# A change to a kernel

A Trainium2 kernel in raw Bass. Each change is traced through the code before it is run; then its result is given, and at the end why.

## The inputs

From the reference program:

~~~python
D_MODEL = 1024
BATCH = 1
SEQ = 512
DEPTH = 1
MEM_TOKENS = 256
D_FF = 2816
NORM_EPS = 1e-6
GDN_HEADS = 4
GDN_HEAD_DIM = 128
GDN_WIDTH = GDN_HEADS * GDN_HEAD_DIM
GDN_CONV = 4
GDN_CHUNK = 64
MOBA_HEADS = 4
MOBA_HEAD_DIM = 64
MOBA_WIDTH = MOBA_HEADS * MOBA_HEAD_DIM
MOBA_BLOCK = 256
MOBA_TOPK = 3
MOBA_Q_BLOCK = 128
MEM_HEADS = 4
MEM_HEAD_DIM = 64
MEM_WIDTH = MEM_HEADS * MEM_HEAD_DIM
D_MIX = GDN_WIDTH + MOBA_WIDTH + MEM_WIDTH
IN_SPLITS = (GDN_WIDTH, GDN_WIDTH, GDN_WIDTH, GDN_WIDTH, GDN_HEADS, GDN_HEADS,
             MOBA_WIDTH, MOBA_WIDTH, MOBA_WIDTH, MEM_WIDTH)
kernel_name = "hymba_gdn_moba_macaron_layer"
_drawn_inputs = setup_inputs
def setup_inputs(seed: int = 0) -> dict:
    key = jax.random.key(seed)
    ks = jax.random.split(key, 24)
    f32 = jnp.float32
    L = DEPTH
    d_in = sum(IN_SPLITS)
    def dense(k, fan_in, fan_out):
        return jax.random.normal(k, (L, fan_in, fan_out), f32) * fan_in ** -0.5
    def gain(k, n):
        return 1.0 + 0.02 * jax.random.normal(k, (L, n), f32)
    dt = jnp.exp(jax.random.uniform(ks[8], (L, GDN_HEADS), f32, math.log(1e-3), math.log(1e-1)))
    return {
        "x": jax.random.normal(ks[0], (BATCH, SEQ, D_MODEL), f32),
        "mem": jax.random.normal(ks[1], (BATCH, MEM_TOKENS, D_MODEL), f32),
        "ffn1_norm": gain(ks[2], D_MODEL),
        "ffn1_w_gate": dense(ks[3], D_MODEL, D_FF),
        "ffn1_w_up": dense(ks[4], D_MODEL, D_FF),
        "ffn1_w_down": dense(ks[5], D_FF, D_MODEL),
        "mix_norm": gain(ks[6], D_MODEL),
        "w_in": dense(ks[7], D_MODEL, d_in),
        "gdn_conv_w": jax.random.normal(ks[9], (L, GDN_CONV, 3 * GDN_WIDTH), f32) * GDN_CONV ** -0.5,
        "gdn_a_log": jnp.log(jax.random.uniform(ks[10], (L, GDN_HEADS), f32, 1.0, 16.0)),
        "gdn_dt_bias": dt + jnp.log(-jnp.expm1(-dt)),
        "gdn_out_norm": gain(ks[11], GDN_HEAD_DIM),
        "moba_q_norm": gain(ks[12], MOBA_HEAD_DIM),
        "moba_k_norm": gain(ks[13], MOBA_HEAD_DIM),
        "mem_norm": gain(ks[14], D_MODEL),
        "w_mem_kv": dense(ks[15], D_MODEL, 2 * MEM_WIDTH),
        "mem_q_norm": gain(ks[16], MEM_HEAD_DIM),
        "mem_k_norm": gain(ks[17], MEM_HEAD_DIM),
        "w_out": dense(ks[18], D_MIX, D_MODEL),
        "ffn2_norm": gain(ks[19], D_MODEL),
        "ffn2_w_gate": dense(ks[20], D_MODEL, D_FF),
        "ffn2_w_up": dense(ks[21], D_MODEL, D_FF),
        "ffn2_w_down": dense(ks[22], D_FF, D_MODEL),
    }
def setup_inputs(seed=0):
    import zlib
    import numpy as np
    out = dict(_drawn_inputs(seed))
    spreads = {}
    factors = {'ffn1_norm': 5.773,
     'mix_norm': 4.022,
     'gdn_out_norm': 20.352,
     'moba_q_norm': 196.241,
     'moba_k_norm': 144.86,
     'mem_norm': 32.981,
     'mem_q_norm': 27.458,
     'mem_k_norm': 33.616,
     'ffn2_norm': 34.517}
    for name, (base, spread) in spreads.items():
        noise = np.random.default_rng([zlib.crc32(name.encode()), seed]).standard_normal(out[name].shape)
        drawn = base * np.exp(spread * noise) if base else spread * noise
        out[name] = __import__('jax').numpy.asarray(drawn.astype(out[name].dtype))
    for name, factor in factors.items():
        out[name] = (out[name] * factor).astype(out[name].dtype)
    return out
~~~

## The kernel

This version passes the check below. Parts that the changes do not touch are left out, as marked.

~~~python
from contextlib import ExitStack
import concourse.bass as bass
from concourse import mybir
F32 = mybir.dt.float32
F32R = mybir.dt.float32r
ALU = mybir.AluOpType
ACT = mybir.ActivationFunctionType
AX = mybir.AxisListType
P = 128
T = 512
NC_ = T // P
D = 1024
KD = D // P
M = 256
# ... lines 15 to 23 left out
PIECES = [0, 2, 4, 6, 8]
NP = len(PIECES) - 1
# ... lines 26 to 34 left out
HALF = T // 2
# ... lines 36 to 46 left out
C_ID, C_UP, C_ONE, C_NEG, C_LEV = 0, P, 2 * P, 3 * P, 4 * P
# ... lines 48 to 58 left out
def build(nc, stream, fast_stream, x_in, mem_in, ab_in, small_in, const_in, out):
    with ExitStack() as ctx:
# ... lines 61 to 64 left out
        def place(name, shape, dt=F32, at=None):
            size = 4
            for n in shape[1:]:
                size *= n
            if at is None:
                at = cursor[0]
                cursor[0] += (size + 31) // 32 * 32
            return nc.alloc_sbuf_tensor_at(name, shape, dt, offset=at), at, at + (size + 31) // 32 * 32
        def operand(name, at):
            hi, _, low_at = place(f"{name}_hi", [P, K2, HALF], F32R, at=at)
            lo, _, _ = place(f"{name}_lo", [P, K2, HALF], F32R, at=low_at)
            total, _, _ = place(f"{name}_sum", [P, K2, HALF], at=low_at)
            return hi, lo, total
        def sem(name):
            return ctx.enter_context(nc.semaphore(name))
        x, _, _ = place("x", [P, KD, T])
        ahi, a_hi0, _ = place("ahi", [P, KD, T], F32R)
        alo, a_lo0, _ = place("alo", [P, KD, T], F32R)
        raw, _, _ = place("raw", [P, RAW, 2048])
        whi, whi_at, _ = place("whi", [P, RING, 2048], F32R)
        wlo, wlo_at, _ = place("wlo", [P, RING, 2048], F32R)
        rbc, _, _ = place("rbc", [P, T])
        cst, _, _ = place("cst", [P, C_N])
        small, _, _ = place("small", [P, S_N])
        rtm, _, _ = place("rtm", [P, 3, NC_])
        rmem, _, _ = place("rmem", [P, 2, MC])
        msq_, _, _ = place("stat_mean", [P, 48])
        root, _, _ = place("stat_root", [P, 48])
        newt, _, _ = place("stat_newton", [P, 48])
        inv0, _, _ = place("stat_inv", [P, 48])
        rqk, _, _ = place("rqk", [P, 8, NC_])
        ratt, _, _ = place("ratt", [P, 6, NC_, 2])
        rmk, _, _ = place("rmk", [P, MC, H])
        gain_qk, _, _ = place("gain_qk", [P, 2])
        gates, _, _ = place("gates", [P, 16, 16])
        rowmax, _, _ = place("rowmax", [P, 4])
        negmax, _, _ = place("negmax", [P, 4])
        rowsum, _, _ = place("rowsum", [P, 4])
        rowinv, _, _ = place("rowinv", [P, 4])
        cursor[0] = (cursor[0] + 255) // 256 * 256
        mid = cursor[0]
        qkv, _, _ = place("qkv", [P, 12, T])
        z, z_at, _ = place("z", [P, H, T])
        mq, _, _ = place("mq", [P, 2, T])
        mk, _, _ = place("mk", [P, 2, T])
        cq, cq_at, _ = place("cq", [P, 2, T])
        mv, _, _ = place("mv", [P, NC_, M])
        ck, _, _ = place("ck", [P, 2, M])
        cv, _, _ = place("cv", [P, MC, M])
        kt, kt_at, _ = place("kt", [P, NC_, H, P])
        pt, pt_at, _ = place("pt", [P, NC_, H, P])
        xt, xt_at, _ = place("xt", [P, NC_, H, P])
        dec, dec_at, _ = place("dec", [P, H, P])
        at_, at_at, _ = place("at", [P, 2, H, P])
        abr, _, _ = place("abr", [P, MV], at=dec_at)
        abhi, _, nxt = place("abhi", [P, MV], F32R, at=at_at)
        ablo, _, _ = place("ablo", [P, MV], F32R, at=nxt)
        _, spare, _ = place("spare", [P, T])
        top = cursor[0]
        assert top <= base + arena_bytes - 600, (top, base + arena_bytes)
        cin, _, nxt = place("cin", [P, 2, T + 4], at=kt_at)
        sqk, _, _ = place("sqk", [P, 4, T], at=xt_at)
        sqa, _, _ = place("sqa", [P, 4, T], at=z_at)
# ... lines 128 to 135 left out
        mem_ptr, _, _ = place("mem_ptr", [P, 2, MC, P], at=xt_at + two)
        decs = [dec, dec, dec, place("dec3", [P, H, P], at=whi_at + slot + two)[0]]
        prob = [place(f"prob{i}", [P, T], at=a_hi0 + i * one)[0] for i in range(4)]
        ptr = [place(f"ptr{i}", [P, 2, NC_, P], at=wlo_at + slot + i * two)[0] for i in range(2)]
        rsb, _, nxt = place("rsb", [P, H, P], at=a_lo0)
        vsb, _, nxt = place("vsb", [P, H, P], at=nxt)
        state, _, _ = place("state", [P, 2, H, P], at=nxt)
        gbuf, _, nxt = place("gbuf", [P, 2, T], at=mid)
        hhi, _, nxt = place("hhi", [P, 4, T], F32R, at=nxt)
        hlo, _, nxt2 = place("hlo", [P, 4, T], F32R, at=nxt)
        sqx, _, _ = place("sqx", [P, KD, T], at=z_at)
        memx, _, nxt = place("memx", [P, KD, M], at=kt_at)
        memhi, _, nxt = place("memhi", [P, KD, M], F32R, at=nxt)
        memlo, _, nxt = place("memlo", [P, KD, M], F32R, at=nxt)
        memsq, _, _ = place("memsq", [P, KD, M], at=cq_at)
        warm, _, _ = place("warm", [P, T], F32R, at=mid)
        msum, _, _ = place("msum", [P, M], at=at_at + 3 * M * 4)
        p6_at = nxt2
        mksq, _, nxt2 = place("mksq", [P, 2, M], at=nxt2)
        ck_rows, _, _ = place("ck_rows", [P, MC, M], at=spare)
        assert nxt2 <= z_at
# ... lines 157 to 163 stand in the diff
        assert nxt2 <= z_at
        EIGHT = 2 * K2 * HALF * 4
        t_at = [[z_at, z_at + EIGHT, z_at + 2 * EIGHT, a_hi0, a_hi0 + EIGHT, a_lo0, a_lo0 + EIGHT],
                [a_lo0, a_lo0 + EIGHT, cq_at, kt_at, kt_at + EIGHT, z_at, z_at + EIGHT]]
        tt = [[operand(f"t{j}_ffn{f}", t_at[f][j]) for j in range(7)] for f in range(2)]
# ... lines 169 to 173 left out
        psum = [ctx.enter_context(nc.psum_tensor(f"bank{i}", [P, T], F32)) for i in range(8)]
        ident, upper = cst[:, C_ID:C_ID + P], cst[:, C_UP:C_UP + P]
        ones, negmask = cst[:, C_ONE:C_ONE + P], cst[:, C_NEG:C_NEG + P]
# ... lines 177 to 181 left out
        def heads(bank):
            return psum[bank][:, :].rearrange("p (h t) -> p h t", h=H)
        def pairs_of(bank):
            return psum[bank][:, :].rearrange("p (j h t) -> p j h t", j=2, h=H)
# ... lines 186 to 194 left out
        def step(bank):
            return psum[bank][:, M:T].rearrange("p (j q t) -> p j q t", j=2, q=2)
# ... lines 197 to 230 left out
        def gcol(n, h, c):
            return gates[:, n, h * NC_ + c:h * NC_ + c + 1]
        cst_in, masks_in, small_sem, ab_sem, out_done = (
            sem(n) for n in ("cst_in", "masks_in", "small_sem", "ab_sem", "out_done"))
        mem_sems = [sem(f"mem_in{i}") for i in range(2)]
        w0_in = [sem(f"w0_in{i}") for i in range(NP - 1)]
        half_in = [sem(f"half_in{i}") for i in range(3)]
        warm_ready = sem("warm_ready")
        piece_hi, piece_lo = sem("piece_hi"), sem("piece_lo")
        gain_ready, cv_raw = sem("gain_ready"), sem("cv_raw")
        x_sem = [sem(f"x_in{i}") for i in range(NP)]
        raw_in = [sem(f"raw_in{i}") for i in range(RAW)]
        w_hi, w_lo, w_used = sem("w_hi"), sem("w_lo"), sem("w_used")
# ... lines 244 to 250 left out
        dve_chain = sem("dve_chain")
# ... lines 252 to 257 left out
        mean_ready, root_ready = sem("mean_ready"), sem("root_ready")
        a_hi, a_lo, sq_ready, stat_done = sem("a_hi"), sem("a_lo"), sem("sq_ready"), sem("stat_done")
        rtm_ready, rbc_ps, r_ready = sem("rtm_ready"), sem("rbc_ps"), sem("r_ready")
# ... lines 261 to 279 left out
        sum_ready = sem("sum_ready")
# ... lines 281 to 302 left out
        STAT_BANKS = [(6, 7), (4, 5), (4, 5)]
        R_BANKS = [7, 5]
# ... lines 305 to 307 left out
        SCORE_BANKS, TURN_BANKS = (2, 3), (7, 0)
# ... lines 309 to 311 left out
        NM = 2 * NC_
# ... lines 313 to 318 left out
        def _(sp):
# ... lines 320 to 323 left out
            for i in range(NP):
                k0, k1 = PIECES[i], PIECES[i + 1]
                part(0, 256 * k0, 256 * k1, w0_in[i] if i < NP - 1 else raw_in[0])
                sp.dma_start(x[:, k0:k1, :], x_in[:, k0:k1, :]).then_inc(x_sem[i], 16)
# ... lines 328 to 331 left out
            sp.wait_ge(w_lo, 1)
            part(2, 0, 1024, half_in[1])
            part(2, 1024, 2048, raw_in[0])
            sp.dma_start(cst[:, 0:C_LEV], const_in[:, 0:C_LEV]).then_inc(cst_in, 16)
            sp.dma_start(cst[:, C_SEL:C_N], const_in[:, C_SEL:C_N]).then_inc(cst_in, 16)
            sp.wait_ge(w_lo, 2)
# ... lines 338 to 348 left out
            def ffn_units(f):
                for i in range(FAST):
                    for g in range(2):
                        if i == 0:
                            sp.wait_ge(w_lo, U_SECOND[f] + 5 + g)
# ... lines 354 to 366 left out
            for u in range(EARLY, U_IN):
                sp.wait_ge(w_lo, u + 1 - RAW)
                unit(u)
            ffn_units(0)
            for u in range(U_IN, UNITS):
                if u < U_IN + RAW:
                    sp.wait_ge(f_lo, POOLED * (FAST - 1) + (11, 14)[u % RAW])
                else:
                    sp.wait_ge(w_lo, u + 1 - RAW)
# ... lines 376 to 382 left out
        def _(pool):
            def split(u):
                pool.wait_ge(w_hi, u + 1)
                parts = 2 if U_SECOND[0] <= u < U_IN or u >= U_FFN[1] else 1
                for c0 in range(0, 2048, 2048 // parts):
                    c1 = c0 + 2048 // parts
                    ins = nc.gpsimd.tensor_tensor(wlo[:, u % RING, c0:c1], raw[:, u % RAW, c0:c1],
                                                  whi[:, u % RING, c0:c1].bitcast(F32), ALU.subtract)
                ins.then_inc(w_lo, 1)
            nc.gpsimd.memset(warm[:].bitcast(F32), 0.0).then_inc(warm_ready, 1)
            pool.wait_ge(w_lo, EARLY)
            def piece_low(f, i, q):
                g = (0, 0, 0, 0, 1, 1, 1, 1, 0, 0, 0, 1, 1, 1)[q]
                src, at = (("raw", 3), ("sum", 0), ("sum", 1), ("sum", 2), ("raw", 3), ("sum", 0), ("sum", 1), ("sum", 2),
                           ("raw", 0), ("raw", 1), ("sum", 3), ("raw", 0), ("raw", 1), ("sum", 3))[q]
# ... lines 398 to 400 left out
                for ring_at, n in places(pos, 1):
                    nc.gpsimd.tensor_tensor(in_ring(wlo, ring_at, n), whole[:, PIECE * at:PIECE * (at + 1)],
                                            in_ring(whi, ring_at, n).bitcast(F32), ALU.subtract).then_inc(f_lo, 1)
            def ffn_low(f):
                for i in range(FAST):
                    for q in range(POOLED):
                        piece_low(f, i, q)
                        if i == 0 and q == 3:
                            pool.wait_ge(t_hi, 7 * f + T_2 + 1)
                            pool.wait_ge(t_sum, 4 * f + 4)
                            nc.gpsimd.tensor_tensor(tt[f][T_2][1][:], t_source(f, T_2), tt[f][T_2][0][:].bitcast(F32),
                                                    ALU.subtract).then_inc(t2_lo, 1)
            def last_down_low(f):
                pool.wait_ge(f_hi, (BODY * FAST + 4) * (f + 1))
                (ring_at, n), = places(LAST_DOWN, 4)
                nc.gpsimd.tensor_tensor(in_ring(wlo, ring_at, n), raw_down[f][:], in_ring(whi, ring_at, n).bitcast(F32),
                                        ALU.subtract).then_inc(f_down_lo, 1)
# ... lines 418 to 435 left out
            for u in range(U_IN, U_IN + 11):
                if u == U_IN + 2:
                    pool.wait_ge(sum_ready, 2)
# ... lines 439 to 456 left out
        def _(act):
            A = nc.scalar
            def weight_hi(u):
# ... lines 460 to 463 left out
                    act.wait_ge(w_used, U_IN)
                elif u >= RING:
                    act.wait_ge(w_used, u + 1 - RING)
                A.activation(whi[:, u % RING, :], raw[:, u % RAW, :], ACT.Copy).then_inc(w_hi, 1)
# ... lines 468 to 473 stand in the diff
                        weight_hi(unit)
                    ready(d)
                    x_high(stage, gain, d)
                    x_square(stage, d)
# ... lines 478 to 482 left out
            def x_square(stage, d):
                A.activation(x_sq[stage][:, d, :], x[:, d, :], ACT.Square).then_inc(sq_ready, 1)
            for i in range(NP):
                k0, k1 = PIECES[i], PIECES[i + 1]
                if i < NP - 1:
                    part_hi(0, 256 * k0, 256 * k1, w0_in[i], 16, piece_hi)
                else:
                    part_hi(0, 256 * k0, 256 * k1, raw_in[0], 16, w_hi)
# ... lines 491 to 493 left out
                for d in range(k0, k1):
                    x_high(0, S_G1, d)
            part_hi(1, 0, 1024, half_in[0], 16, piece_hi)
            part_hi(1, 1024, 2048, raw_in[1], 16, w_hi)
# ... lines 498 to 505 left out
            part_hi(2, 0, 1024, half_in[1], 16, piece_hi)
            part_hi(2, 1024, 2048, raw_in[0], 32, w_hi)
            act.wait_ge(w_used, 1)
            part_hi(3, 0, 1024, half_in[2], 16, piece_hi)
            part_hi(3, 1024, 2048, raw_in[1], 32, w_hi)
# ... lines 511 to 517 stand in the diff
                A.activation(ck_rows[:, c, :], psum[4 + c][:, 0:M], ACT.Copy).then_inc(ck_raw, 1)
                A.activation(mksq[:, c, :], psum[4 + c][:, 0:M], ACT.Square).then_inc(ck_sq, 1)
            def silu_scaled_gate(f, unit):
                for a in range(2):
                    act.wait_ge(gate_scaled, 2 * CLASSIC * f + 2 * unit + a + 1)
# ... lines 523 to 538 left out
            def pieces_high(f, i, q, n):
# ... lines 540 to 544 left out
                else:
                    g = 2 if q >= 14 else 0 if q in (0, 1, 2, 3, 8, 9, 10) else 1
                    src, at = {0: ("raw", 3), 1: ("sum", 0), 4: ("raw", 3), 5: ("sum", 0), 8: ("raw", 0), 10: ("sum", 3),
                               11: ("raw", 0), 13: ("sum", 3), 14: ("raw", 0)}[q]
# ... lines 549 to 665 left out
            for n in range(6):
                weight_hi(U_IN + n + 2)
                if n == 0:
                    sqrt(1, NC_)
                    sqrt(2, MC)
                    sqrt(3, 4 * MC)
# ... lines 672 to 764 left out
            def o_row_copy():
                act.wait_ge(o_rows, NC_ - 1)
                act.wait_ge(s_upd, 4 * (NC_ - 1))
                act.wait_ge(o_ps, NC_ - 1)
                A.activation(state[:, 0, 0:NC_ - 1, :], heads(STAT_BANK)[:, 0:NC_ - 1, :], ACT.Copy).then_inc(o_row_sb, 1)
# ... lines 770 to 776 left out
            sqrt(4, 32)
# ... lines 778 to 795 left out
            sqrt(5, 16, 32)
# ... lines 797 to 823 left out
            sqrt(6, 32)
# ... lines 825 to 901 left out
            sqrt(7, 16)
# ... lines 903 to 907 left out
                if h == 0:
                    act.wait_ge(pv_done, 2 * NM)
                A.activation(ahi[:, h, :], qkv[:, 8 + h, :], ACT.Copy).then_inc(y_hi, 1)
            weight_hi(U_OUT + 3)
# ... lines 912 to 919 stand in the diff
        def _(dve):
            V = nc.vector
            links = [0]
            def link(ins):
                links[0] += 1
                ins.then_inc(dve_chain, 1)
                dve.wait_ge(dve_chain, links[0])
            def mean(n, src, dst, scale):
                V.tensor_scalar(dst, src, scale, EPS, ALU.mult, ALU.add).then_inc(mean_ready, 1)
                dve.wait_ge(mean_ready, n + 1)
            def rsqrt(n, width, dst, done, c0=0):
                cols = slice(c0, c0 + width)
                m, y, t, i0 = msq_[:, cols], root[:, cols], newt[:, cols], inv0[:, cols]
                dve.wait_ge(root_ready, n + 1)
# ... lines 934 to 938 left out
            def x_low(stage, gain, d):
                dve.wait_ge(a_hi, KD * stage + d + 1)
                V.scalar_tensor_tensor(out=x_lo[stage][:, d, :], in0=x[:, d, :], scalar=col(gain + d),
                                       in1=x_hi[stage][:, d, :].bitcast(F32), op0=ALU.mult,
                                       op1=ALU.subtract).then_inc(a_lo, 1)
            def sum_tiles(sq, done):
                link(V.tensor_tensor(sq[:, 0:4, :], sq[:, 0:4, :], sq[:, 4:8, :], ALU.add))
                link(V.tensor_tensor(sq[:, 0:2, :], sq[:, 0:2, :], sq[:, 2:4, :], ALU.add))
                V.tensor_tensor(sq[:, 0, :], sq[:, 0, :], sq[:, 1, :], ALU.add).then_inc(done, 1)
# ... lines 948 to 979 stand in the diff
                dve.wait_ge(root_ready, n + 1)
                link(V.reciprocal(sq[:, 5, :], sq[:, 4, :]))
                link(V.scalar_tensor_tensor(out=total, in0=wide, scalar=-0.5, in1=sq[:, 5, :],
                                            op0=ALU.mult, op1=ALU.mult))
                link(V.tensor_tensor(total, total, sq[:, 5, :], ALU.mult))
                V.scalar_tensor_tensor(out=rbc[:], in0=total, scalar=1.5, in1=sq[:, 5, :], op0=ALU.add,
                                       op1=ALU.mult).then_inc(r_ready, 1)
                dve.wait_ge(r_ready, stage + 1)
            def part_lo(u, c0, c1, split, count, done):
# ... lines 989 to 996 stand in the diff
                                           op1=ALU.subtract).then_inc(mem_lo, 1)
            for i in range(NP):
                k0, k1 = PIECES[i], PIECES[i + 1]
                if i < NP - 1:
                    part_lo(0, 256 * k0, 256 * k1, piece_hi, i + 1, piece_lo)
                else:
                    part_lo(0, 256 * k0, 256 * k1, w_hi, 1, w_lo)
                if i == 0:
                    dve.wait_ge(small_sem, 16)
                for d in range(k0, k1):
                    x_low(0, S_G1, d)
# ... lines 1008 to 1014 stand in the diff
                link(V.tensor_tensor(memsq[:, 0:2, :], memsq[:, 0:2, :], memsq[:, 2:4, :], ALU.add))
                V.tensor_tensor(msum[:, :], memsq[:, 0, :], memsq[:, 1, :], ALU.add).then_inc(mem_sum, 1)
            def mem_norms():
                dve.wait_ge(mem_stat, 1)
                mean(2, psum[7][:, 0:MC], msq_[:, 0:MC], 1.0 / D)
                rsqrt(2, MC, rmem[:, 0, :], rm_ready)
                dve.wait_ge(rm_ready, 1)
                for c in range(MC):
                    V.tensor_scalar(cv[:, c, :], cv[:, c, :], rmem[:, 0, c:c + 1], None, ALU.mult).then_inc(cv_ready, 1)
                link(V.tensor_tensor(rmem[:, 1, :], rmem[:, 0, :], rmem[:, 0, :], ALU.mult))
                by_head = rmem[:, 0:2, :].unsqueeze(3).broadcast_to([P, 2, MC, H])
                link(V.scalar_tensor_tensor(out=msq_[:, 0:4 * MC].rearrange("p (c h) -> p c h", c=MC), in0=rmk[:],
                                            scalar=1.0 / DH, in1=by_head[:, 1, :, :], op0=ALU.mult, op1=ALU.mult))
                mean(3, msq_[:, 0:4 * MC], msq_[:, 0:4 * MC], 1.0)
                rsqrt(3, 4 * MC, rmk[:].rearrange("p c h -> p (c h)"), dve_chain)
                links[0] += 1
                dve.wait_ge(dve_chain, links[0])
                link(V.tensor_tensor(rmk[:], rmk[:], by_head[:, 0, :, :], ALU.mult))
# ... lines 1033 to 1041 left out
            def gate_scale(f, unit):
                n = 2 * FG * f + 2 * unit
                for a in range(2):
# ... lines 1045 to 1048 left out
                    V.tensor_tensor(gbuf[:, a, :], psum[a][:], rbc[:], ALU.mult).then_inc(gate_scaled, 1)
            def hidden(f, unit, low=True):
                n, c = 2 * FG * f + 2 * unit, 2 * CLASSIC * f + 2 * unit
                for a in range(2):
                    dve.wait_ge(silu_done, n + a + 1)
                    r = psum[R_BANKS[f]] if unit == 0 else rbc
# ... lines 1055 to 1061 left out
            def hidden_low(f, unit):
                n, b = 2 * FG * f + 2 * unit, 2 * (unit % 2)
                for a in range(2):
                    dve.wait_ge(h_hi, n + a + 1)
                    V.tensor_tensor(hlo[:, b + a, :], gbuf[:, a, :], hhi[:, b + a, :].bitcast(F32),
                                    ALU.subtract).then_inc(h_lo, 1)
            def normalize(f):
                gain = (S_G1, S_G2)[f]
                for k in range(KD):
                    V.scalar_tensor_tensor(out=x_norm[f][:, k, :], in0=x[:, k, :], scalar=col(gain + k),
                                           in1=psum[R_BANKS[f]][:], op0=ALU.mult, op1=ALU.mult).then_inc(xn_ready, 1)
            def t_total(f, j):
# ... lines 1074 to 1086 left out
                V.tensor_tensor(t_source(f, j), a, b, ALU.subtract).then_inc(t_sum, 1)
            def t_low(f, j):
                dve.wait_ge(t_hi, 7 * f + j + 1)
                V.tensor_tensor(tt[f][j][1][:], t_source(f, j), tt[f][j][0][:].bitcast(F32),
                                ALU.subtract).then_inc(t_lo, 1)
# ... lines 1092 to 1110 left out
            def down_low(f, i):
                dve.wait_ge(f_hi, (BODY * FAST + 4) * f + down_at(i) + 4)
                c0 = 0
                for ring_at, m in places(down_at(i), 4):
                    ins = V.tensor_tensor(in_ring(wlo, ring_at, m), raw_down[f][:, c0:c0 + m],
                                          in_ring(whi, ring_at, m).bitcast(F32), ALU.subtract)
                    c0 += m
                ins.then_inc(f_down_lo, 1)
            def combine(f, i, g):
# ... lines 1120 to 1122 left out
                link(V.tensor_tensor(u2[:, g, :], p6[:, g, :], xb[:, 0:HALF], ALU.subtract))
                link(V.tensor_tensor(p6[:, g, :], u2[:, g, :], yb[:, 0:HALF], ALU.subtract))
                V.tensor_tensor(xb[:, HALF:T], yb[:, HALF:T], p6[:, g, :], ALU.add).then_inc(c22_done, 1)
            def fix(f, i, g):
# ... lines 1127 to 1129 left out
                V.tensor_tensor(yb[:, 0:HALF], yb[:, 0:HALF], u2[:, g, :], ALU.subtract)
# ... lines 1131 to 1139 left out
            def fast_hidden_low(f, i):
                b = (i + CLASSIC) % 2
                for e in range(2):
                    dve.wait_ge(h_hi, 2 * FG * f + 2 * (i + CLASSIC) + e + 1)
                    V.tensor_tensor(quarters(hlo, b, e), two(e), quarters(hhi, b, e).bitcast(F32),
                                    ALU.subtract).then_inc(h_lo, 1)
# ... lines 1146 to 1149 left out
            def ffn(f):
                d0 = KD * FG * f
                gate_scale(f, 0)
                if f == 0:
                    dve.wait_ge(ab_hi, 1)
                    V.tensor_tensor(ablo[:], abr[:], abhi[:].bitcast(F32), ALU.subtract).then_inc(ab_lo, 1)
                    mem_sums()
                    dve.wait_ge(ck_raw, MC)
                    dve.wait_ge(ck_sq, MC)
                    for c in range(MC):
# ... lines 1160 to 1167 stand in the diff
                t_total(f, T_1)
                t_total(f, T_3)
                t_low(f, T_B11)
                t_low(f, T_1)
                for d in range(K2):
# ... lines 1173 to 1198 left out
                for i in range(FAST):
# ... lines 1200 to 1234 left out
                    else:
# ... lines 1236 to 1238 left out
                        for d in range(3):
                            ffn_add(before, d)
                        weight_sums(f, i + 1, 0)
                        for d in range(3, KD):
                            ffn_add(before, d)
# ... lines 1244 to 1250 stand in the diff
                if d >= 1:
                    x_low(1, S_GM, d - 1)
            x_low(1, S_GM, KD - 1)
            V.memset(cin[:, :, 0:3], 0.0).then_inc(dve_chain, 1)
            links[0] += 1
            x_stat(1, 1)
            dve.wait_ge(dve_chain, links[0])
            def evacuate(q, dst):
                dve.wait_ge(p_done, q + 1)
                V.tensor_tensor(dst, psum[in_bank(q)][:], rbc[:], ALU.mult).then_inc(p_evac, 1)
# ... lines 1261 to 1272 left out
            turned_sums = psum[7][:].rearrange("p (c j t) -> p j c t", c=NC_, j=4)[:, :, :, 0]
# ... lines 1274 to 1321 left out
            V.scalar_tensor_tensor(out=gate_hc(G_G), in0=gate_hc(G_LN), scalar=-1.0,
                                   in1=rowmax[:].unsqueeze(2).broadcast_to([P, H, NC_]), op0=ALU.mult,
# ... lines 1324 to 1326 left out
            V.tensor_tensor(gate(G_GT), gate(G_GL), gate(G_GC), ALU.subtract).then_inc(g_dve, 1)
# ... lines 1328 to 1348 left out
            def qk_norm():
                dve.wait_ge(sqa_used, 3)
                mean(6, psum[7][:].rearrange("p (c j t) -> p j c t", c=NC_, j=4)[:, :, :, 0:2],
                     msq_[:, 0:32].rearrange("p (j c e) -> p j c e", j=4, c=NC_), 1.0 / DH)
# ... lines 1353 to 1363 left out
            def prep_decay(c):
# ... lines 1365 to 1368 left out
                for h in range(H):
                    i = V.scalar_tensor_tensor(out=decs[c][:, h, :], in0=heads(PREP_BANKS[c][0])[:, h, :],
                                               scalar=gcol(G_GK, h, c), in1=negmask, op0=ALU.subtract, op1=ALU.add)
# ... lines 1372 to 1396 left out
            def level_zero(pair):
                dve.wait_ge(bt_ps, pair + 1)
                V.tensor_tensor(xn[pair][:].rearrange("p j h t -> p (j h) t"),
                                cst[:, C_IDC:C_IDC + DH].unsqueeze(1).broadcast_to([P, 2 * H, DH]),
                                psum[Y_BANKS[0]][:, :].rearrange("p (m t) -> p m t", m=2 * H),
                                ALU.subtract).then_inc(x_upd, 2)
            def level_update(pair, l):
                dve.wait_ge(xyx_ps, n_y(pair, l) + 1)
                if l < LAST:
                    dve.wait_ge(x_upd, n_x(pair, l))
                    for e in range(2):
                        x_e = xn[pair][:, :, e::2, :]
                        V.tensor_tensor(x_e, x_e, step(Y_BANKS[e]), ALU.subtract).then_inc(x_upd, 1)
# ... lines 1410 to 1448 left out
            def result_low(p):
                c, t = divmod(p, 2)
                dve.wait_ge(yb_hi, p + 1)
                V.tensor_tensor(alo[:, 4 + t, c * P:(c + 1) * P], psum[TURN_BANKS[0]][:, 0:P],
                                ahi[:, 4 + t, c * P:(c + 1) * P].bitcast(F32), ALU.subtract).then_inc(yb_lo, 1)
            def mem_low_part(t):
                dve.wait_ge(ym_hi, t + 1)
                V.tensor_tensor(alo[:, 6 + t, :], cq[:, t, :], ahi[:, 6 + t, :].bitcast(F32),
                                ALU.subtract).then_inc(ym_lo, 1)
# ... lines 1458 to 1610 left out
            link(V.scalar_tensor_tensor(out=newt[:, 0:16].rearrange("p (h c) -> p h c", h=H),
                                        in0=psum[STAT_BANK][:].rearrange("p (c h t) -> p h c t", c=NC_, h=H)[:, :, :, 0],
# ... lines 1613 to 1623 left out
            for h in range(H):
# ... lines 1625 to 1629 left out
                if h >= 1:
                    dve.wait_ge(y_hi, h)
                    V.tensor_tensor(alo[:, h - 1, :], qkv[:, 7 + h, :], ahi[:, h - 1, :].bitcast(F32),
                                    ALU.subtract).then_inc(y_lo, 1)
            dve.wait_ge(y_hi, H)
            V.tensor_tensor(alo[:, H - 1, :], qkv[:, 11, :], ahi[:, H - 1, :].bitcast(F32),
                            ALU.subtract).then_inc(y_lo, 1)
# ... lines 1637 to 1642 left out
            x_stat_wide(2, 8)
# ... lines 1644 to 1647 left out
        def _(pe):
# ... lines 1649 to 1659 left out
                return ins
            def wparts(u, k, c0, n, width):
                return wslice(whi, u, k, c0, n, width), wslice(wlo, u, k, c0, n, width)
            def x_stats(stage):
                pe.wait_ge(sum_ready, stage + 1)
# ... lines 1665 to 1678 stand in the diff
                return E.matmul(psum[bank][:, c0:c0 + P], column, ident, start=True, stop=True)
            def spread_pair(bank, c0, two, used=False):
                for e in range(2):
                    i = E.matmul(psum[bank][e * DH:(e + 1) * DH, c0:c0 + P], two[:, e:e + 1].broadcast_to([P, DH]),
                                 ident, start=True, stop=True)
                    if used and e == 0:
# ... lines 1685 to 1691 stand in the diff
            def mem_keys_values():
# ... lines 1693 to 1700 stand in the diff
                    for c in range(MC):
                        i = split_product(psum[4 + c][:], wparts(U_MEM + k // 4, k % 4, 0, 2 * M, 2 * M),
                                          (memhi[:, k, c * P:(c + 1) * P], memlo[:, k, c * P:(c + 1) * P]),
                                          k, KD - 1, flip=True, used=c == 0 and k % 4 == 0)
                        if k == KD - 1:
                            i.then_inc(ck_ps, 1)
            def mem_stats():
                pe.wait_ge(mem_sum, 1)
                for c in range(MC):
                    i = E.matmul(psum[7][:, c:c + 1], msum[:, c * P:(c + 1) * P], ones[:, 0:1], start=True, stop=True)
# ... lines 1711 to 1719 left out
            def up_tile(u, a, bank, done, free=None, used=False, stage=0):
                if free is not None:
                    pe.wait_ge(*free)
                for k in range(KD):
                    i = split_product(psum[bank][:], wparts(u, k, a * P, P, 256),
# ... lines 1725 to 1747 left out
            def seventh(f, i, q, j, bank, h, start, fresh, done=None):
# ... lines 1749 to 1756 left out
                for k in range(K2):
                    w = tuple(in_ring(part, at + k * P, P) for part in (whi, wlo))
                    for m, (a, b) in enumerate(((w[0], hi), (w[0], lo), (w[1], hi))):
                        ins = E.matmul(psum[bank][:, HALF * h:HALF * (h + 1)], a, b[:, k, :],
# ... lines 1761 to 1778 left out
            def first_pair(u, bank, done):
                for k in range(KD):
                    if u == U_FIRST:
                        pe.wait_ge(a_hi, k + 1)
                        if k in PIECES[:NP - 1]:
                            pe.wait_ge(piece_lo, PIECES.index(k) + 1)
                        if k == PIECES[NP - 1]:
                            pe.wait_ge(w_lo, 1)
                        pe.wait_ge(a_lo, k + 1)
                    elif k == 0:
                        pe.wait_ge(piece_lo, NP)
                    elif k == 4:
                        pe.wait_ge(w_lo, 2)
                    for a in range(2):
                        i = split_product(psum[bank + a][:], wparts(u, k, a * P, P, 256),
                                          (ahi[:, k, :], alo[:, k, :]), k, KD - 1,
                                          used=u > U_FIRST and k == 0 and a == 0)
                        if k == KD - 1:
                            i.then_inc(done, 1)
            def ffn(f, stage):
                n0, u0, d0 = 2 * FG * f, U_FFN[f], KD * FG * f
                if f == 0:
                    pe.wait_ge(warm_ready, 1)
                    for _ in range(28):
                        E.matmul(psum[7][:], warm[:, 0:P], warm[:], start=True, stop=True)
# ... lines 1804 to 1810 stand in the diff
                    for k in range(KD):
                        pe.wait_ge(a_lo, KD * stage + k + 1)
                        i = split_product(psum[0][:], wparts(u0, k, 0, P, 256),
                                          (x_hi[stage][:, k, :], x_lo[stage][:, k, :]), k, KD - 1,
# ... lines 1815 to 1817 left out
                    pe.wait_ge(w_lo, u0 + 2)
                    for k in range(KD):
                        if k == KD // 2:
                            x_sums(stage)
# ... lines 1822 to 1826 left out
                for n in range(1, CLASSIC):
                    v, done = U_SECOND[f] + 3 * (n - 1), 2 * CLASSIC * f + 2 * n
                    pe.wait_ge(w_lo, v + 1)
                    for a in range(2):
                        up_tile(v, a, a, gate_done, (gate_scaled, done - 1 + a), a == 0, stage)
                    pe.wait_ge(w_lo, v + 2)
                    for a in range(2):
                        up_tile(v + 1, a, 2 + a, up_done, (h_done, n0 + 2 * n - 1 + a), a == 0, stage)
                    pe.wait_ge(w_lo, v + 3)
# ... lines 1836 to 1864 left out
            def in_part(q, n, a, k0, k1):
                if k0 == 0 and n >= 6:
                    pe.wait_ge(w_lo, U_IN + n + 1)
                if k0 == 0 and q >= 4:
                    pe.wait_ge(p_evac, q - 3 if q < 12 else q - 1 if q < 24 else q)
                for k in range(k0, k1):
                    i = split_product(psum[in_bank(q)][:], wparts(U_IN + n, k, a * P, P, 256),
                                      (ahi[:, k, :], alo[:, k, :]), k, KD - 1, used=n >= 2 and a == 0 and k == 0)
                if k1 == KD:
# ... lines 1874 to 1876 left out
            def mv_part(c, k0, k1):
                q = 12 + c
                if k0 == 0:
                    pe.wait_ge(w_lo, U_IN + 7)
                    pe.wait_ge(ab_lo, 1)
                    pe.wait_ge(p_evac, q - 3 if c < 2 else q - 1)
                for k in range(k0, k1):
# ... lines 1884 to 1887 left out
                if k1 == KD:
                    i.then_inc(p_done, 1)
            def att_stats(i):
                pe.wait_ge(sqa_ready, i + 1)
                if i in (0, 2):
                    pe.wait_ge(mean_ready, 5 + i // 2)
                for c in range(NC_):
                    m = 2 * (stat_row(i) * NC_ + c)
# ... lines 1896 to 1898 left out
            def qk_sums(g):
                pe.wait_ge(sqk_ready, 4 * g + 4)
                for j in range(4):
                    i = E.matmul(psum[6][32 * j:32 * j + 32, :], ones[:, 0:32], sqk[:, j, :], start=True, stop=True)
                i.then_inc(qk_rows, 1)
            def qk_turn(g):
# ... lines 1905 to 1909 left out
                for c in range(NC_):
                    i = E.transpose(psum[7][:, c * P:(c + 1) * P], sqk[:, 0, c * P:(c + 1) * P], ident)
                i.then_inc(qk_turned, 1)
            for n in range(6):
                pe.wait_ge(w_lo, U_IN + n + 1)
                if n == 0:
# ... lines 1916 to 1922 left out
                    x_stats(1)
# ... lines 1924 to 1927 left out
                if n == 1:
                    x_spread(1)
# ... lines 1930 to 1934 left out
            def att_rows():
                pe.wait_ge(sqa_ready, 6)
                pe.wait_ge(mean_ready, 6)
# ... lines 1938 to 1941 left out
            def att_turn():
                pe.wait_ge(att_row_sb, 1)
                for c in range(NC_):
                    i = E.transpose(psum[7][:, c * P:(c + 1) * P], sqa[:, 2, c * P:(c + 1) * P], ident)
                i.then_inc(sqa_used, 1)
            def gate_sums():
                pe.wait_ge(g_dve, 3)
                E.matmul(psum[6][:, 64:80], upper, gates[:, G_G, :], start=True, stop=True)
                E.matmul(psum[6][:, 80:96], ones, gates[:, G_G, :], start=True, stop=True).then_inc(g_pe, 1)
# ... lines 1951 to 2068 left out
            def mem_turn(p):
                pe.wait_ge(pr_ready, 2 * p + 2)
                if p == 0:
                    pe.wait_ge(mean_ready, 7)
# ... lines 2073 to 2102 left out
            def turn(p, e):
# ... lines 2104 to 2114 left out
                for b in range(n):
                    bank, m = (TURN_BANKS[0], e * n + b) if p < 4 else (TURN_BANKS[e], b)
                    i = E.transpose(psum[bank][:, m * P:(m + 1) * P], prob[a % 4][:, b * P:(b + 1) * P], ident)
# ... lines 2118 to 2129 left out
            def mk_spread(t):
# ... lines 2131 to 2135 left out
                for c in range(NC_):
# ... lines 2137 to 2178 left out
            def o_stats(c):
# ... lines 2180 to 2183 left out
                for h in range(H):
                    if c < NC_ - 1:
                        i = E.matmul(psum[STAT_BANK][32 * h:32 * h + 32, cs], ones[:, 0:32], qkv[:, H + h, cs],
                                     start=True, stop=True)
                    else:
                        m = c * P + 32 * h
                        i = E.matmul(psum[STAT_BANK][:, m:m + 1], qkv[:, H + h, cs], ones[:, 0:1], start=True,
                                     stop=True)
                i.then_inc(o_rows if c < NC_ - 1 else o_stat, 1)
            def o_turn():
                pe.wait_ge(o_row_sb, 1)
                for c in range(NC_ - 1):
# ... lines 2196 to 2367 left out
            pe.wait_ge(w_lo, U_OUT + 2)
# ... lines 2369 to 2376 left out
            for c in range(NC_):
                for h in range(H):
                    rows = slice(32 * h, 32 * h + 32)
                    pick = 32 * h + h * NC_ + c
                    i = E.matmul(psum[h][:, c * P:(c + 1) * P], ident[rows, pick:pick + 1].broadcast_to([32, P]),
                                 state[rows, 0, 0, :], start=True, stop=True)
                    if c == NC_ - 1:
# ... lines 2384 to 2392 left out
            for d in range(4, KD):
                if d % 2 == 0:
                    pe.wait_ge(w_lo, U_OUT + d // 2 + 1)
# ... lines 2396 to 2479 left out
~~~

## The check

Each version is built for the chip and then run in the instruction-level simulator with its race detector on. The run must end, and the outputs must be finite and agree with the reference within bounds. A version can fail by a data race, a semaphore race, a deadlock, NaN or inf, wrong values, a read of memory that it has not written, or a refusal by the build. The simulator fills memory that was never written with NaN and refuses most reads of bytes that still belong to an earlier tile.

## Change 1, to the kernel above

~~~diff
--- before.py
+++ after.py
@@ -157,7 +157,8 @@
         ahi2, _, _ = place("ahi2", [P, KD, T], F32R, at=kt_at)
         alo2, _, _ = place("alo2", [P, KD, T], F32R, at=z_at)
         sqx2, _, nxt2 = place("sqx2", [P, KD, T], at=mid + 2 * T * 4)
-        sum2_hi, sum2_lo, ones_r = (place(f"sum2_{i}", [P, T], F32R, at=nxt2 - (KD - i) * T * 4)[0] for i in (1, 2, 7))
+        sum_hi, sum_lo, ones_r = ([place(f"sum{s}_{i}", [P, T], F32R, at=end - (KD - i) * T * 4)[0]
+                                   for s, end in ((0, z_at + KD * T * 4), (2, nxt2))] for i in (1, 2, 7))
         x_hi, x_lo, x_sq = (ahi, ahi, ahi2), (alo, alo, alo2), (sqx, sqx, sqx2)
         p6, _, nxt2 = place("p6", [P, 2, HALF], at=p6_at)
         u2, _, nxt2 = place("u2", [P, 2, HALF], at=nxt2)
@@ -468,6 +469,9 @@
             def sqrt(n, width, c0=0):
                 act.wait_ge(mean_ready, n + 1)
                 A.activation(root[:, c0:c0 + width], msq_[:, c0:c0 + width], ACT.Sqrt).then_inc(root_ready, 1)
+            def wide_root(stage, n):
+                act.wait_ge(mean_ready, n + 1)
+                A.activation(x_sq[stage][:, 4, :], psum[STAT_BANKS[stage][1]][:], ACT.Sqrt).then_inc(root_ready, 1)
             def x_parts(stage, gain, ready, unit=None):
                 for d in range(KD):
                     if d == 3 and unit is not None:
@@ -511,7 +515,7 @@
             A.activation(memsq[:, :, :], memx[:, :, :], ACT.Square).then_inc(mem_sq, 1)
             act.wait_ge(ab_sem, 16)
             A.activation(abhi[:], abr[:], ACT.Copy).then_inc(ab_hi, 1)
-            sqrt(0, NC_)
+            wide_root(0, 0)
             weight_hi(4)
             act.wait_ge(ck_ps, 2)
             for c in range(MC):
@@ -912,8 +916,7 @@
             weight_hi(U_OUT + 4)
             x_parts(2, S_G2, lambda d: act.wait_ge(xo_added, d + 1), U_OUT + 5)
             weight_hi(U_SECOND[1])
-            act.wait_ge(mean_ready, 9)
-            A.activation(x_sq[2][:, 4, :], psum[STAT_BANKS[2][1]][:], ACT.Sqrt).then_inc(root_ready, 1)
+            wide_root(2, 8)
             ffn_start(1)
             ffn_bodies(1)
         @block.vector
@@ -948,32 +951,32 @@
             def x_stat(stage, n):
                 dve.wait_ge(sq_ready, KD * (stage + 1))
                 sum_tiles(x_sq[stage], sum_ready)
-                if stage == 0:
-                    mem_low(4, 8)
-                    part_lo(2, 0, 1024, piece_hi, NP + 1, piece_lo)
-                    part_lo(2, 1024, 2048, w_hi, 3, w_lo)
                 dve.wait_ge(stat_done, stage + 1)
                 mean(n, psum[STAT_BANKS[stage][0]][:, 0:NC_], msq_[:, 0:NC_], 1.0 / D)
                 rsqrt(n, NC_, rtm[:, stage, :], rtm_ready)
-                if stage == 1:
-                    dve.wait_ge(rtm_ready, 2)
-                    mem_norms()
-                if stage == 0:
-                    part_lo(3, 0, 1024, piece_hi, NP + 2, piece_lo)
-                    part_lo(3, 1024, 2048, w_hi, 4, w_lo)
-                dve.wait_ge(rbc_ps, stage + 1)
+                dve.wait_ge(rtm_ready, 1)
+                mem_norms()
+                dve.wait_ge(rbc_ps, 1)
                 V.tensor_copy(rbc[:], psum[STAT_BANKS[stage][1]][:]).then_inc(r_ready, 1)
                 dve.wait_ge(r_ready, stage + 1)
             def x_stat_wide(stage, n):
-                sq = x_sq[stage]
-                total, wide = (psum[b][:] for b in STAT_BANKS[stage])
+                sq, b = x_sq[stage], stage // 2
+                total, wide = (psum[bank][:] for bank in STAT_BANKS[stage])
                 dve.wait_ge(sq_ready, KD * (stage + 1))
                 link(V.tensor_tensor(sq[:, 0:4, :], sq[:, 0:4, :], sq[:, 4:8, :], ALU.add))
-                link(V.tensor_copy(ones_r[:, 0:P], ones))
+                if stage == 0:
+                    dve.wait_ge(cst_in, 32)
+                link(V.tensor_copy(ones_r[b][:, 0:P], ones))
                 link(V.tensor_tensor(sq[:, 0:2, :], sq[:, 0:2, :], sq[:, 2:4, :], ALU.add))
                 link(V.tensor_tensor(wide, sq[:, 0, :], sq[:, 1, :], ALU.add))
-                link(V.tensor_copy(sum2_hi[:], wide))
-                V.tensor_tensor(sum2_lo[:], wide, sum2_hi[:].bitcast(F32), ALU.subtract).then_inc(sum_ready, 1)
+                link(V.tensor_copy(sum_hi[b][:], wide))
+                V.tensor_tensor(sum_lo[b][:], wide, sum_hi[b][:].bitcast(F32), ALU.subtract).then_inc(sum_ready, 1)
+                if stage == 0:
+                    part_lo(2, 0, 1024, piece_hi, NP + 1, piece_lo)
+                    part_lo(2, 1024, 2048, w_hi, 3, w_lo)
+                    mem_low()
+                    part_lo(3, 0, 1024, piece_hi, NP + 2, piece_lo)
+                    part_lo(3, 1024, 2048, w_hi, 4, w_lo)
                 dve.wait_ge(sum_ready, stage + 1)
                 dve.wait_ge(stat_done, stage + 1)
                 mean(n, total, wide, 1.0 / D)
@@ -989,8 +992,8 @@
                 dve.wait_ge(split, count)
                 V.tensor_tensor(wlo[:, u % RING, c0:c1], raw[:, u % RAW, c0:c1],
                                 whi[:, u % RING, c0:c1].bitcast(F32), ALU.subtract).then_inc(done, 1)
-            def mem_low(k0, k1):
-                for k in range(k0, k1):
+            def mem_low():
+                for k in range(KD):
                     dve.wait_ge(mem_hi, k + 1)
                     V.scalar_tensor_tensor(out=memlo[:, k, :], in0=memx[:, k, :], scalar=col(S_GMEM + k),
                                            in1=memhi[:, k, :].bitcast(F32), op0=ALU.mult,
@@ -1008,7 +1011,6 @@
             part_lo(1, 0, 1024, piece_hi, NP, piece_lo)
             part_lo(1, 1024, 2048, w_hi, 2, w_lo)
             dve.wait_ge(gain_ready, 2)
-            mem_low(0, 4)
             def mem_sums():
                 dve.wait_ge(mem_sq, 1)
                 link(V.tensor_tensor(memsq[:, 0:4, :], memsq[:, 0:4, :], memsq[:, 4:8, :], ALU.add))
@@ -1160,8 +1162,7 @@
                         V.tensor_copy(cv[:, c, :], psum[4 + c][:, M:2 * M]).then_inc(cv_raw, 1)
                     link(V.tensor_reduce(rmk[:].rearrange("p c h -> p (c h)"),
                                          mksq[:].rearrange("p c (h d) -> p (c h) d", h=H), AX.X, ALU.add))
-                else:
-                    link(V.tensor_copy(psum[R_BANKS[f]][:], rbc[:]))
+                link(V.tensor_copy(psum[R_BANKS[f]][:], rbc[:]))
                 hidden(f, 0)
                 normalize(f)
                 gate_scale(f, 1)
@@ -1244,7 +1245,7 @@
                         weight_sums(f, i + 1, 1)
                         fix(f, i, 0)
                 dve.wait_ge(x_added, d0 + KD * (FG - 1))
-            x_stat(0, 0)
+            x_stat_wide(0, 0)
             ffn(0)
             for d in range(KD):
                 ffn_add(KD * (FG - 1), d)
@@ -1665,14 +1666,14 @@
                 for c in range(NC_):
                     i = E.matmul(psum[STAT_BANKS[stage][0]][:, c:c + 1], x_sq[stage][:, 0, c * P:(c + 1) * P], ones[:, 0:1],
                                  start=True, stop=True)
-                    if c == 0 and stage > 0:
+                    if c == 0:
                         i.then_inc(w_used, 1)
                 i.then_inc(stat_done, 1)
             def x_sums(stage):
                 pe.wait_ge(sum_ready, stage + 1)
                 for e in range(2):
-                    i = E.matmul(psum[STAT_BANKS[stage][0]][:], ones_r[:, 0:P],
-                                 (sum2_hi, sum2_lo)[e][:], start=(e == 0),
+                    i = E.matmul(psum[STAT_BANKS[stage][0]][:], ones_r[stage // 2][:, 0:P],
+                                 (sum_hi, sum_lo)[e][stage // 2][:], start=(e == 0),
                                  stop=(e == 1))
                 i.then_inc(stat_done, 1)
             def spread(bank, c0, column):
@@ -1685,7 +1686,7 @@
                         i.then_inc(w_used, 1)
                 return i
             def x_spread(stage):
-                pe.wait_ge(rtm_ready, stage + 1)
+                pe.wait_ge(rtm_ready, 1)
                 for c in range(NC_):
                     i = spread(STAT_BANKS[stage][1], c * P, rtm[:, stage, c:c + 1].broadcast_to([P, P]))
                 i.then_inc(rbc_ps, 1)
@@ -1693,8 +1694,6 @@
                 for k in range(KD):
                     if k % 4 == 0:
                         pe.wait_ge(piece_lo, NP + 1 + k // 4)
-                    if k == 2:
-                        x_spread(0)
                     if k % 4 == 2:
                         pe.wait_ge(w_lo, U_MEM + 1 + k // 4)
                     pe.wait_ge(mem_lo, k + 1)
@@ -1804,7 +1803,7 @@
                     first_pair(U_FIRST, 0, gate_done)
                     first_pair(U_FIRST + 1, 2, up_done)
                     pe.wait_ge(cst_in, 32)
-                    x_stats(0)
+                    x_sums(0)
                     mem_keys_values()
                 else:
                     pe.wait_ge(w_lo, u0 + 1)
~~~

### Trace

1. Hunks in order.
 - Placement: `sum2_hi, sum2_lo, ones_r` become pairs. Index 0 ends at `z_at + KD*T*4`, index 1 at `nxt2`.
 - ACT: a new `wide_root(stage, n)`. `sqrt(0, NC_)` becomes `wide_root(0, 0)`, and the stage 2 inline form becomes `wide_root(2, 8)`.
 - DVE: `x_stat` loses its stage 0 parts. `x_stat_wide` gains a `cst_in` wait and the `part_lo`/`mem_low` work, and writes banks `STAT_BANKS[0] = (6, 7)`.
 - `mem_low` runs all eight k in one call, and the early `mem_low(0, 4)` goes.
 - `ffn`: the copy of `rbc` into `psum[R_BANKS[f]]` now runs for both f.
 - `x_stat(0, 0)` becomes `x_stat_wide(0, 0)`.
 - PE: `x_stats` always increments `w_used`. `x_sums` indexes by `stage // 2`. `x_spread` waits `rtm_ready` 1. The `x_spread(0)` call is removed, and `x_stats(0)` becomes `x_sums(0)`.

2. Addresses. With `end = z_at + 16384`, index i starts at `z_at + 16384 - (8-i)*2048 = z_at + i*2048`. So `sum_hi[0]` is the bytes of `sqx[:, 1, :]`, `sum_lo[0]` those of row 2, and `ones_r[0]` those of row 7. `sqx` covers z (8192), mq (4096) and mk (4096), and stops at `cq_at`, where `memsq` begins. For index 1, `nxt2` is the end of `sqx2`, as before. There is no overlap with memory-token buffers, and no space grows.

3. Are those rows dead when overwritten? Row 7 is read by the first add (`sq[:, 4:8, :]`), which is linked, and `ones_r` is copied after it. Row 2 is read by the linked second add. Row 1 is read by the linked add into `wide`, and `sum_hi` is written after that link. `sum_lo` reads `sum_hi` after a link. Row 4 is written by ACT after `mean_ready` 1, long after the first add. These overlays are ordered.

4. Who writes `ones` before its new reader? `cst[:, 0:C_LEV]` and the second constant DMA each add 16 to `cst_in`, and DVE waits for 32, which is the full total. SP issues them after `w_lo` 1, which DVE gives in `part_lo(0, ...)` earlier in its own stream. Neither a cycle nor an unwritten read results.

5. Counts. `mean(0)` gives `mean_ready` 1, and `wide_root(0, 0)` waits 1 and gives `root_ready` 1. `stat_done`: one from `x_sums(0)`, a second from `x_stats(1)`, a third from `x_sums(2)`. `r_ready` gets one per stage. `rtm_ready` and `rbc_ps` are now first raised by stage 1, matching the waits for 1. `w_used` was raised only for stage > 0 in `x_stats`; it is now called with stage 1 only in the printed lines, so the count is the same.

6. Could the moved `mem_low` deadlock? PE passes `x_sums(0)` on `sum_ready` 1, then `mem_keys_values` needs `piece_lo` 5 and 6, `w_lo` 3 and 4, and `mem_lo` 1..8. DVE supplies all of these before its `stat_done` wait. `part_lo(3)` needs ACT, which waits `w_used` 1, raised by the first matmul of `first_pair(U_FIRST + 1, ...)`; that needs `piece_lo` 4 or 5 and `w_lo` from units 0 and 1, done earlier. No cycle appears.

7. Operands of the wide form. `link(V.tensor_tensor(wide, sq[:, 0, :], sq[:, 1, :], ALU.add))` has two SBUF inputs and writes fp32 to PSUM, which is legal. `mean` reads bank 6 and writes bank 7, with one PSUM input. `wide_root` reads bank 7 on ACT. `sum_lo` takes one PSUM input and one SBUF input. All are allowed.

8. Bank 7 has a new first writer from DVE. Who used it before? PE's `ffn(0)` begins with 28 times `E.matmul(psum[7][:], warm[:, 0:P], warm[:], start=True, stop=True)`, after `warm_ready` 1. These carry no increment in the printed loop. Formerly the next writer of bank 7 was `x_spread(0)` on PE itself, and DVE touched the bank only after `rbc_ps`. Now DVE writes all of bank 7 before it waits for `stat_done`.

9. Does something carry PE progress to DVE before that write? The DVE waits up to it are:
 - `piece_hi` 1..4, `w_hi` 1, `small_sem`, `a_hi` 1..8;
 - `piece_hi` 5, `w_hi` 2, `gain_ready` 2;
 - `sq_ready` 8, `cst_in` 32 and its own chain.
 
 ACT's printed work behind these waits on DMAs (`w0_in`, `raw_in`, `half_in`). Its first printed PE wait is `act.wait_ge(w_used, 1)`, after `part_hi(2, ...)`, and feeds only unit 3, which DVE reads after the write to bank 7. Up to there SP waits only on `w_lo` 1, which is DVE's own. Pool's `warm_ready` goes toward PE. The waits `gate_done` and `stat_done` come later. ACT's lines 498 to 505, probably where the squares stand, are left out; a PE wait there could close this, but no printed line shows one.

10. So the 28 PE writes of bank 7 and the DVE write of `wide` have no path between them. The Trainium skill's PSUM page says a TensorE write and a VectorE access to one bank and quadrant at once raise a collision; the hardware does not arbitrate. Even when timing keeps them apart, a late warm matmul would overwrite `wide` with zeros before `sum_hi` reads it. Issue order gives no help across two engines.

11. Do later users of bank 7 hold? After `mean` writes it, ACT reads it after `mean_ready`. DVE then copies `rbc` into `psum[7]`, linked, for `hidden` and `normalize`. `mem_sums()` raises `mem_sum` before that copy, and `mem_stats` writes columns 0:2 of bank 7. Where PE calls `mem_stats` is left out; the old bank 7 contents had to live until `normalize` as well, so the same guard would cover the copy if it waits on `xn_ready`. This stays unseen.

12. The t buffers at `z_at` follow in DVE order, after `stat_done` for PE's reads and after `root_ready` for ACT's write. That place closes.

13. Weighing: addresses, counts and progress close. The outstanding fault is the DVE write of bank 7 against the PE warm-up matmuls, which no printed wait orders. It is met early. The forecast is a data race on PSUM bank 7; what remains in doubt is only the hidden ACT lines before the squares.

Verdict before the run: it fails with a data race (chance of passing: 27 in 100).

### Result

The version failed with a data race.

~~~text
PsumBankConflict: PSUM bank conflict (core 0): DVE WRITE(bank7) and the earlier PE WRITE(bank7) both use PSUM bank 7, partitions 0-31, and nothing orders them: the earlier instruction is PE instruction #28 and engine DVE is only synchronized with PE instructions through #0.
Prior Instruction I-4572 :  PE Matmult out=[dt.float32@bank7_set:[[512, 128], [1, 512]]] in=[dt.float32r@warm_122_set:[[512, 128], [1, 512]], dt.float32r@warm_122_set:[[512, 128], [1, 128]]] start_tensor_calc=True stop_tensor_calc=True tile_size=(128, 128) tile_position=(0, 0) 
Current Instruction I-2318 : DVE TensorTensor wait:S[dve_chain]>=3 out=[dt.float32@bank7_set:[[512, 128], [1, 512]]] in=[dt.float32@sqx_117_set:[[4096, 128], [1, 512]], dt.float32@sqx_117_set+512:[[4096, 128], [1, 512]]] op=AluOpType.add  update:S[dve_chain]++1
~~~

## Trying a fix

Step 10 found it: PE instruction #28, the prior line, is a warm-up matmul; the current line is the DVE add into `wide`, reading `sqx`. DVE knows PE only through #0. Moving the warm-up to bank 0 leaves bank 7 without an earlier PE writer.

~~~diff
--- before.py
+++ after.py
@@ -1800,5 +1800,5 @@
                     pe.wait_ge(warm_ready, 1)
                     for _ in range(28):
-                        E.matmul(psum[7][:], warm[:, 0:P], warm[:], start=True, stop=True)
+                        E.matmul(psum[0][:], warm[:, 0:P], warm[:], start=True, stop=True)
                     first_pair(U_FIRST, 0, gate_done)
                     first_pair(U_FIRST + 1, 2, up_done)
~~~

Bank 0 is next written by `first_pair(U_FIRST, 0, gate_done)` on PE itself, starting afresh, and DVE reads it only behind `gate_done`. No count or space changes. The risk is a second fault at a left-out wait: bank 6 reused by PE, formerly covered by the `rtm_ready` wait of `x_spread(0)`, bank 7 reused by PE, or `mem_stats` against the new copy of `rbc`. Those guards likely hold through `xn_ready`. Chance of passing: 77 in 100.

The patched version passed the check.

The pass confirms that with the warm-up on bank 0 the detector finds no unordered pair on bank 7 or elsewhere; no chip ran the patched version. The patch cures the fault, adds no wait and keeps the whole change and all 28 matmuls. That DVE reads bank 0 only behind `gate_done`, and that `xn_ready` guards later reuse, are guesses at left-out lines.

## Why change 1 failed

The rule that decides the case is in the message, and the Trainium skill's PSUM page agrees: accesses by two engines to one bank and quadrant need an order between them, since the hardware does not arbitrate. In the earlier passing kernel, DVE first read bank 7 only after `rbc_ps`; PE matmuls complete in program order, so that increment covered the warm-up. A chip would be exposed: an overlap raises the collision error.

The trace in hindsight. Steps 8 to 10 decided it: the same bank, the same pair and the missing wait. Step 9 is false in "`piece_hi` 5" as a wait before the bank 7 write, while its "`piece_hi` 1..4" holds: with `NP` 4 the first loop waits 1 to 3 and `part_lo(1, 0, 1024, piece_hi, NP, piece_lo)` waits 4; 5 comes only after the write. Step 6 is false in "`piece_lo` 4 or 5": `pe.wait_ge(piece_lo, NP)` is 4. It is also false that the matmul raising `w_used` 1 needs `w_lo` from unit 1: that increment belongs to `k == 0`, and `pe.wait_ge(w_lo, 2)` comes only at `k == 4`. Step 9 is too narrow where it says that the wait on `w_used` 1 "feeds only unit 3": the ACT stream is in order, so `mem_sq`, `ab_hi` and the `root_ready` of `wide_root(0, 0)` stand behind it too, and DVE waits for each only after the bank 7 write. None of these changes the finding.

Step 9 left open a PE wait in omitted ACT lines; the failing run settles that none helps. Step 11 rested on the unprinted place of `mem_stats`; the pass of the patched version shows no fault there in the simulator.

To carry over. When a change gives an engine a new read or write of a PSUM bank, list every access by another engine to the same bank and quadrants, throwaway warm-up matmuls included. For each, find the semaphores that order the two accesses; where there are none, add an order or use another bank.
